# A change to a kernel

A Trainium2 kernel in raw Bass. Each change is traced through the code before it is run; then its result is given, and at the end why.

## The inputs

From the reference program:

~~~python
D_MODEL = 1024
BATCH = 1
SEQ = 256
DEPTH = 2
N_A = DEPTH // 2
N_B = DEPTH - N_A
D_FF = 2816
D_RNN = 1280
N_GATE_BLOCKS = 5
GATE_BW = D_RNN // N_GATE_BLOCKS
CONV_WIDTH = 4
LRU_C = 8.0
N_HEADS = 16
HEAD_DIM = D_MODEL // N_HEADS
DILATION_PAIRS = ((128, 1), (512, 4), (2048, 16))
N_GROUPS = len(DILATION_PAIRS)
DEEPNORM_ALPHA = float((2 * DEPTH) ** 0.25)
DEEPNORM_BETA = float((8 * DEPTH) ** -0.25)
LN_EPS = 1e-5
NEG_INF = -1e30
N_META = 16
CHUNK = 128
PAD = (-N_META) % CHUNK
RET_HEADS = 4
RET_DK = 48
RET_DV = 96
RET_QK = RET_HEADS * RET_DK
RET_W = RET_HEADS * RET_DV
POOL_WINDOWS = (2, 4, 8, 16)
POOL_GROUP = 64
POOL_W = len(POOL_WINDOWS) * POOL_GROUP
FOX_HEADS = 6
FOX_DH = 64
FOX_W = FOX_HEADS * FOX_DH
D_MIX = RET_W + POOL_W + FOX_W
IN_SPLITS = (RET_QK, RET_QK, RET_W, RET_W, POOL_W, FOX_W, FOX_W, FOX_W, FOX_HEADS)
D_IN = sum(IN_SPLITS)
D_FF_2 = -(-8 * D_MODEL // (3 * 256)) * 256
ROPE_BASE = 10000.0
NEG_INF_2 = -1e30
def setup_inputs(seed=0):
    out = dict(first_inputs(seed))
    for name, value in second_inputs(seed + 1).items():
        if name != "x":
            out[name + "_2"] = value
    return out
def setup_inputs(seed=0):
    import zlib
    import numpy as np
    out = dict(_drawn_inputs(seed))
    spreads = {}
    factors = {'rg_conv_b': 5.294,
     'rg_gate_b': 8.0,
     'ln_emb_g_2': 5.212,
     'ln_emb_b_2': 5.05,
     'ret_gn_g_2': 8.0,
     'ln1_g_2': 3.87,
     'ln1_b_2': 3.765,
     'ln2_g_2': 4.111,
     'ln2_b_2': 3.903}
    for name, (base, spread) in spreads.items():
        noise = np.random.default_rng([zlib.crc32(name.encode()), seed]).standard_normal(out[name].shape)
        drawn = base * np.exp(spread * noise) if base else spread * noise
        out[name] = __import__('jax').numpy.asarray(drawn.astype(out[name].dtype))
    for name, factor in factors.items():
        out[name] = (out[name] * factor).astype(out[name].dtype)
    return out
~~~

## The kernel

This version passes the check below. Parts that the changes do not touch are left out, as marked.

~~~python
import numpy as np
import concourse.bass as bass
from concourse import mybir
P = 128
D = 1024
KD = D // P
SEQ = 256
META = 16
TOK = SEQ + META
FF = 2816
KF = FF // P
HALF_F = KF // 2
# ... lines 13 to 20 left out
H_PARTS = ((0, 5), (5, 8), (8, 10))
# ... lines 22 to 29 left out
TOKEN_TILES = (slice(0, P), slice(P, SCORES))
# ... lines 31 to 44 left out
CENTRE_OF = [c for c, (first, end) in enumerate(CENTRE_PARTS) for _ in range(first, end)]
# ... lines 46 to 59 left out
MIX_SLOT = {t: s for s, t in enumerate(MIX_ORDER)}
# ... lines 61 to 86 left out
class Stage:
    def __init__(self, name, chunks, tiles, units):
        self.name, self.chunks, self.tiles, self.units = name, chunks, tiles, units
        self.cols = tiles * P
        self.n0 = self.u0 = 0
def plan():
# ... lines 93 to 99 left out
    n, u = 0, SLOTS
    for st in s:
        st.n0, st.u0 = n, u
        n += st.chunks
        u += st.units
    for a, b in zip(s, s[1:]):
        a.next = b
    s[-1].next = None
    return s
def build(nc, x_in, meta_in, par_in, con_in, bias_in, con2_in, poolw_in, weights, out):
    fp32, fp32r = mybir.dt.float32, mybir.dt.float32r
    ALU, ACT = mybir.AluOpType, mybir.ActivationFunctionType
    AX = mybir.AxisListType
    stages = plan()
    by_name = {st.name: st for st in stages}
    first = -(-nc.sbuf_base // 32) * 32
    slab_bytes = nc.sbuf_usable_end - first - 64
    slab = nc.sbuf_tensor("slab", [P, slab_bytes // 4], fp32)
    slab.__enter__()
    cursor = [first]
    def place(name, free, dtype=fp32):
        t = nc.alloc_sbuf_tensor_at(name, [P, *free], dtype, offset=cursor[0])
        cursor[0] += -(-4 * int(np.prod(free)) // 32) * 32
        assert cursor[0] <= first + slab_bytes, name
        return t
    raw = [place(f"raw{i}", [CHUNK]) for i in range(SLOTS)]
    whi = [place(f"whi{i}", [CHUNK], fp32r) for i in range(SLOTS)]
    wlo = [place(f"wlo{i}", [CHUNK], fp32r) for i in range(SLOTS)]
    x_split = place("x_split", [2, KD, TOK], fp32r)
    x_hi, x_lo = x_split[:, 0], x_split[:, 1]
    ax = place("ax", [KD, TOK])
    r_at = cursor[0]
# ... lines 132 to 137 stand in the diff
    h_hi, h_lo = h_split[:, 0], h_split[:, 1]
    con = place("con", [3 * P])
    ident, ones_d, ones_head = con[:, 0:P], con[:, P:2 * P], con[:, 2 * P:3 * P]
    par = place("par", [N_PAR])
    ab = place("ab", [N_LN * KD])
    eps = place("eps", [1])
    sums = place("sums", [2, TOK])
    msq = place("msq", [3])
    var_t = place("var_t", [3])
    std_t = place("std_t", [3])
    rstd_t = place("rstd_t", [3])
    spare = place("spare", [1])
    frow = place("frow", [2, TOK])
    sgate = place("sgate", [2, TOK])
    prod = place("prod", [2, TOK])
    spc = place("spc", [KR])
    nspc = place("nspc", [KR])
    lser = place("lser", [5, KR])
    mix_at = cursor[0]
    uc = place("uc", [KR, SEQ])
    dec = place("dec", [KR, SEQ])
    tnh = place("tnh", [KR, SEQ])
    ybr = place("ybr", [KR, SEQ])
    cursor[0] = mix_at
    kT = place("kT", [KD, SEQ])
    v_tok = place("v_tok", [2, D])
    qT = place("qT", [2, GROUPS, SEQ])
    dist = place("dist", [GROUPS, SCORES])
    s_even = place("s_even", [2, GROUPS, SCORES])
# ... lines 167 to 172 left out
    cursor[0] = hhi_at + KD * TOK * 4
    s_odd = place("s_odd", [2, GROUPS, SCORES])
    assert cursor[0] <= hlo_at
    s_pair = (s_even, s_odd)
    cursor[0] = mix_at
# ... lines 178 to 183 left out
    cursor[0] = sq_at
    upad = place("upad", [2, CONV - 1 + SEQ])
    a2 = place("a2", [KR // 2, SEQ])
    cursor[0] = sq_at
    small = place("small", [2, 2, SEQ])
    whole = place("whole", [2, 2, SEQ])
    cursor[0] = sq_at
    osb = place("osb", [RET_HEADS, TOK])
    vf_at = cursor[0]
# ... lines 193 to 197 left out
    assert cursor[0] <= hhi_at
    cursor[0] = vf_at
    vr = place("vr", [3, TOK])
    cursor[0] = r_at
# ... lines 202 to 205 left out
    cursor[0] = hhi_at + MIX_K * TOK * 4
# ... lines 207 to 209 left out
    assert cursor[0] <= hlo_at
    cursor[0] = hlo_at + MIX_K * TOK * 4
    c_parts = place("c_parts", [TOK], fp32r)
    rot_in_at = cursor[0]
    rot_in = place("rot_in", [4, TOK])
    rtmp = place("rtmp", [2, TOK])
    rot_at = cursor[0]
    rot = place("rot", [4, TOK])
    assert cursor[0] <= hlo_at + KF * TOK * 4
    cursor[0] = rot_at
    sqh = place("sqh", [RET_HEADS, TOK])
    cursor[0] = rot_in_at
    vr_tok = place("vr_tok", [3, RET_HEADS * RET_DV])
    assert cursor[0] <= rot_at
# ... lines 224 to 226 left out
    def sem(name):
        s = nc.semaphore(name)
        sems.append(s)
        return s.__enter__()
    x_landed = [sem(f"x_landed{i}") for i in range(2)]
    par_landed = sem("par_landed")
    inputs_in = sem("inputs_in")
    zeros = sem("zeros")
    bias_landed = sem("bias_landed")
    con2_landed = sem("con2_landed")
    raw_landed = [sem(f"raw_landed{i}") for i in range(SLOTS)]
    w_hi_done = sem("w_hi_done")
    w_lo_done = sem("w_lo_done")
    chunk_used = sem("chunk_used")
    acc_free = sem("acc_free")
    x_hi_done = sem("x_hi_done")
    x_ready = sem("x_ready")
    ax_done = sem("ax_done")
    gate_done = sem("gate_done")
    small_out = sem("small_out")
    gate_whole = sem("gate_whole")
    up_whole = sem("up_whole")
    prod_done = sem("prod_done")
    half_added = sem("half_added")
    h_hi_done = sem("h_hi_done")
    h_ready = sem("h_ready")
    mean_done = sem("mean_done")
    shift_done = sem("shift_done")
    shifted = sem("shifted")
    ax_shifted = sem("ax_shifted")
# ... lines 257 to 263 stand in the diff
    var_ready = sem("var_ready")
    std_done = sem("std_done")
    rstd_done = sem("rstd_done")
    spread = sem("spread")
    xn_done = sem("xn_done")
    y_done = sem("y_done")
    out_landed = sem("out_landed")
    dve_step = sem("dve_step")
    act_step = sem("act_step")
    ser_e = sem("ser_e")
    spc_done = sem("spc_done")
    u_raw = sem("u_raw")
    pad_zero = sem("pad_zero")
    conv_done = sem("conv_done")
    u_hi_done = sem("u_hi_done")
    u_ready = sem("u_ready")
    tanh_done = sem("tanh_done")
    iu_done = sem("iu_done")
    dec_done = sem("dec_done")
    a2_done = sem("a2_done")
    v_arg = sem("v_arg")
    v_root = sem("v_root")
    gelu_done = sem("gelu_done")
    rg_prod = sem("rg_prod")
    rg_hi = sem("rg_hi")
    rg_ready = sem("rg_ready")
    vT_done = sem("vT_done")
    v_copied = sem("v_copied")
    round_scored = sem("round_scored")
# ... lines 293 to 331 left out
    block = block_guard.__enter__()
# ... lines 333 to 346 left out
    def ahead(st, i, j):
        cols = st.cols
        if isinstance(i, int) and SLOTS * i + j + AHEAD >= st.chunks:
            if st.next is None:
                return None
            cols = st.next.cols
        return *at(st, i, j + AHEAD), cols
    def early_split(st, i, j):
        return (st.name == "o" or st.name.startswith("mixo")) and isinstance(i, int) and SLOTS * i + j < 2
# ... lines 356 to 358 left out
    norm_no = {name: n for n, (name, _, _) in enumerate(norms)}
    version, versions = {"start": 0}, 1
    for name, _, kind in norms:
# ... lines 362 to 364 left out
    tok0 = lambda T: TOK - T
    x_of = {}
    now = "start"
    for st in stages:
        x_of[st.name] = version[now]
        if st.name in norm_no:
            now = st.name if st.name in version else "emb"
    tokens = {st.name: SEQ if st.n0 < by_name["mix0"].n0 or st.n0 > by_name["mix1"].n0 else TOK for st in stages}
    h_at = lambda st: META if st.name == "mixo1" else 0
    token_starts = lambda T: [tok0(T) + min(t * P, T - P) for t in range(-(-T // P))]
    two_banks = lambda s: s % 2
    round_bank = lambda n, e: 2 + 2 * (n % 2) + e
    mix_evicted = lambda st, kind, n: st.u0 + MIX_SLOT[kind, n] + 1
# ... lines 378 to 380 left out
    carry = slice(LOGIT_ROW - HD, LOGIT_ROW - HD + LOGIT_ROWS)
    norm_stages = [x[0] for x in norms if x[0] != "emb"]
    behind_norm = {a.next.name for a in stages if a.name in norm_no and a.next}
    acc = lambda bank, T: ps[:, bank, 0:T]
    two_parts = lambda st: st.name[:-1] in ("in", "out") and tokens[st.name] == SEQ
    part = lambda bank, n: ps[:, bank, SEQ * n:SEQ * (n + 1)]
    halves_added = {f: sum(KD - 1 for g in range(f) if tokens[f"out{g}"] == SEQ) for f in range(6)}
    pairs_apart = {f: sum(KF for g in range(f) if tokens[f"in{g}"] == SEQ) for f in range(6)}
    h_base = [KF * f for f in range(6)]
    @block.sync
    def _(sp):
        def load(st, i, j, first=False):
            n, slot, _ = at(st, i, j)
            if not first:
                sp.wait_ge(w_lo_done, n - SLOTS + 1)
            sp.dma_start(raw[slot][:, 0:st.cols], weights[st.name][SLOTS * i + j]).then_inc(raw_landed[slot], 16)
        for st in stages:
            start = 0
            if st.n0 == 0:
                for j in range(SLOTS):
                    load(st, 0, j, first=True)
                    if j < 2:
                        half = slice(KD // 2 * j, KD // 2 * (j + 1))
                        sp.dma_start(r[:, half, META:TOK], x_in[:, half, :]).then_inc(x_landed[j], 16)
                    if j == 1:
                        sp.dma_start(par[:, :], par_in).then_inc(par_landed, 16)
                sp.dma_start(con[:, :], con_in).then_inc(inputs_in, 16)
                sp.dma_start(r[:, :, 0:META], meta_in).then_inc(inputs_in, 16)
                start = 1
            if st.name == "in1":
                sp.wait_ge(rg_ready, len(H_PARTS))
                sp.dma_start(dist[:, :, :], bias_in).then_inc(bias_landed, 16)
            if st.name == "in3":
                sp.wait_ge(at_ready, PAIRS)
                for j in range(SLOTS):
                    load(st, 0, j)
                    part = slice(N_B * j // SLOTS, N_B * (j + 1) // SLOTS)
                    sp.dma_start(con2[:, part], con2_in[:, part]).then_inc(con2_landed, 16)
                sp.dma_start(poolw[:, :, :, ], poolw_in).then_inc(con2_landed, 16)
                start = 1
            full = st.chunks // SLOTS
            if full - start > 1:
                with sp.Fori(start, full) as i:
                    for j in range(SLOTS):
                        load(st, i, j)
            else:
                full = start
            for s in range(SLOTS * full, st.chunks):
                load(st, s // SLOTS, s % SLOTS)
        for k in range(KD):
            sp.wait_ge(y_done, KD + k + 1)
            sp.dma_start(out[:, k, :], r[:, k, META:TOK]).then_inc(out_landed, 16)
        sp.wait_ge(out_landed, 16 * KD)
    @block.tensor
    def _(pe):
        def products(slot, tile, hi, lo, bank, T, start, stop, rows=P):
            w = slice(tile * P, (tile + 1) * P)
# ... lines 438 to 440 left out
        def wide_products(slot, tile, split, bank, start, stop):
            w = slice(tile * P, (tile + 1) * P)
            nc.tensor.matmul(ps[:, bank, :], whi[slot][:, w], split, start=start, stop=False)
            return nc.tensor.matmul(part(bank, 0), wlo[slot][:, w], split[:, 0], start=False, stop=stop)
        def x_tile(k, T):
            return x_hi[:, k, tok0(T):TOK], x_lo[:, k, tok0(T):TOK]
        def x_products(st, slot, k, bank):
            T = tokens[st.name]
            if two_parts(st):
                return wide_products(slot, k, x_split[:, :, k, tok0(T):TOK], bank, k == 0, k == KD - 1)
            return products(slot, k, *x_tile(k, T), bank, T, k == 0, k == KD - 1)
        def from_x(st, i, j, bank, behind, arriving=False):
            n, slot, _ = at(st, i, j)
# ... lines 454 to 468 left out
        def all_from_x(st, behind):
            pe.wait_ge(acc_free, st.u0)
            if st.n0:
                first_chunks(st)
            else:
                for j in range(FIRST):
                    from_x(st, 0, j, j, st.u0, arriving=True)
# ... lines 476 to 478 left out
        def from_h(st, i, j, tiles, ready=None, begun=None):
            first = isinstance(i, int) and i == 0
            todo = [k for k in range(tiles) if not (begun and first and k in begun[j])]
            if len(todo) == tiles:
                pe.wait_ge(acc_free, SLOTS * i + (st.u0 + j - 3))
                pe.wait_ge(w_lo_done, at(st, i, j)[0] + 1)
            for n, k in enumerate(todo):
                if ready and j == 0 and first:
# ... lines 487 to 490 left out
        def h_products(st, i, j, k, start, stop):
            T = tokens[st.name]
            t = slice(h_at(st), h_at(st) + T)
            rows = RET_DV if st.name.startswith("mixo") and k < RET_HEADS else P
            return products(at(st, i, j)[1], k, h_hi[0:rows, k, t], h_lo[0:rows, k, t], j, T, start, stop, rows)
        def begin(st, j, k, first=0):
            if k == first:
                pe.wait_ge(acc_free, st.u0)
                pe.wait_ge(w_lo_done, st.n0 + j + 1)
            h_products(st, 0, j, k, k == first, False)
        def keep_warm(count):
            for _ in range(count):
                nc.tensor.matmul(acc(7, SEQ), h_hi[:, 0, 0:P], h_hi[:, 0, 0:SEQ], start=True, stop=True)
        def shift(st, i, j):
            if isinstance(i, int) and i == 0 and j == (2 if st.chunks == 2 * KD else 1):
                T = tokens[st.name]
                pe.wait_ge(inputs_in, 32)
                pe.wait_ge(acc_free, st.u0 + 1)
                nc.tensor.matmul(acc(7, T), ones_d, r[:, 0, tok0(T):TOK], start=True, stop=True).then_inc(shift_done, 1)
        def ffn(f):
            st = by_name[f"in{f}"]
            all_from_x(st, lambda i, j: 2 * i + (st.u0 + j // 2 - 1))
            so = by_name[f"out{f}"]
            T = tokens[so.name]
            def half(i, j):
                n, slot, _ = at(so, i, j)
                if j % 2 == 0:
                    pe.wait_ge(acc_free, 2 * i + (so.u0 + j // 2 - 1))
                pe.wait_ge(w_lo_done, n + 1)
                for t in range(HALF_F):
# ... lines 521 to 523 left out
                    if two_parts(so) and not (isinstance(i, int) and 4 * i + j >= so.chunks - 2):
# ... lines 525 to 530 left out
        def layer_norm(name):
            n = norm_no[name]
            T = norms[n][1]
            t = slice(tok0(T), TOK)
            starts = token_starts(T)
            started = []
            def means(tile, first=False, last=False):
                return nc.tensor.matmul(acc(4, T), ones_d, tile[:, t], start=first, stop=last)
            def token_means(tile, col, last=False):
                for m, c in enumerate(starts):
# ... lines 541 to 544 left out
            if name == "emb":
# ... lines 546 to 549 left out
                ins.then_inc(mean_done, 1)
                pe.wait_ge(emb_squares, 1)
                ins = token_means(sums[:, 1, :], 4, True)
            else:
                pe.wait_ge(sums_done, norm_stages.index(name) + 1)
                token_means(sums[:, 0, :], 0)
                token_means(sums[:, 1, :], 4)
                pe.wait_ge(acc_free, by_name[name].u0 + by_name[name].units)
                token_means(r[:, KD - 1, :], 0)
                pe.wait_ge(sq_done, KD * (n + 1))
                ins = token_means(sq[:, KD - 1, :], 4, True)
            ins.then_inc(stat_done, 1)
            if name == "emb":
                keep_warm(6)
            else:
                if n:
                    pe.wait_ge(xc_done, CENTRES * n)
                means(sums[:, 0, :], first=True)
                means(r[:, KD - 1, :], last=True).then_inc(mean_done, 1)
            pe.wait_ge(rstd_done, n + 1)
            for m, c in enumerate(starts):
# ... lines 571 to 574 left out
        def recurrent():
            st, so = by_name["rg"], by_name["rg_out"]
            pe.wait_ge(acc_free, st.u0)
            first_chunks(st)
            dense = [s for s, (kind, _) in enumerate(RG_ORDER) if kind != "gate"]
            for s in range(FIRST, st.chunks):
                kind, b = RG_ORDER[s]
                i, j = s // SLOTS, s % SLOTS
                if kind != "gate":
                    c = dense.index(s)
                    from_x(st, i, j, c % 4, st.u0 + (dense[c - 4] + 1 if c >= 4 else 0))
                    continue
                n, slot, _ = at(st, i, j)
                pe.wait_ge(w_lo_done, n + 1)
                if b:
                    pe.wait_ge(acc_free, st.u0 + RG_ORDER.index(("gate", b - 1)) + 1)
# ... lines 591 to 601 left out
            def ready(k):
                for n, (first, _) in enumerate(H_PARTS):
                    if k == first:
                        pe.wait_ge(rg_ready, n + 1)
            steps(pe, so.chunks, lambda i, j: from_h(so, i, j, KR, ready=ready, begun=(early, early, (), ())))
        def keys_values():
            st = by_name["kv"]
            all_from_x(st, lambda i, j: SLOTS * i + (st.u0 + j - 3))
            pe.wait_ge(acc_free, st.u0 + st.units)
            for t in range(2):
                for m in range(KD):
                    last = nc.tensor.transpose(ps[:, 4 + 2 * t + m // 4, (m % 4) * P:(m % 4 + 1) * P],
                                               sq[:, m, t * P:(t + 1) * P], ident)
            last.then_inc(vT_done, 1)
        def attention():
            st = by_name["q"]
            pe.wait_ge(acc_free, st.u0)
            pe.wait_ge(v_copied, 4)
            def query(s):
                if s == 0:
                    first_chunks(st)
                if s >= FIRST:
                    from_x(st, s // SLOTS, s % SLOTS, two_banks(s), st.u0 + s - 1)
            def scores(n):
                hp, g = n // GROUPS, n % GROUPS
                pe.wait_ge(acc_free, st.u0 + n + 1)
                if n >= 2:
                    pe.wait_ge(round_biased, n - 1)
                for queries, keys in ((slice(0, P), slice(0, P)), (slice(P, SEQ), slice(0, SEQ))):
                    for e in range(2):
                        rows = slice(HD * e, HD * (e + 1))
# ... lines 633 to 656 left out
            so = by_name["o"]
# ... lines 658 to 687 left out
        def hybrid(l):
            st = by_name[f"mix{l}"]
            pe.wait_ge(acc_free, st.u0)
            pe.wait_ge(con2_landed, 16 * (SLOTS + 1))
            f0 = FOX_HEADS * l
            def tile(s):
                if s == 0:
                    first_chunks(st)
                if s >= FIRST:
                    from_x(st, s // SLOTS, s % SLOTS, mix_bank(s), st.u0 + max(0, s - (3 if s < 6 else 1)))
            def token_tiles(t):
                return slice(QT_AT[t], QT_AT[t] + QT[t])
            def fox_scores(pair):
# ... lines 701 to 715 left out
                for q in range(3):
                    for h in heads:
                        rows = slice(HD * (h % 2), HD * (h % 2 + 1))
                        nc.tensor.matmul(out(h, q), qf[rows, pair, token_tiles(q)], kf[rows, pair, 0:FOX_COLS[q]],
                                         start=q != 1, stop=False, skip_group_check=True)
                for q in range(3):
                    for h in heads:
                        rows = slice(HD * (h % 2), HD * (h % 2 + 1))
# ... lines 724 to 764 left out
            def ret_scores():
                pe.wait_ge(rot_done, 4 * (l + 1))
                for k in range(3):
                    for half in range(2):
                        for h in range(RET_HEADS):
                            rows = slice(32 * h, 32 * h + 32)
# ... lines 771 to 775 left out
            def ret_values(h):
# ... lines 777 to 779 left out
                by_values(o, vr_tok, slice(RET_DV * h, RET_DV * (h + 1)), decayed(h)).then_inc(ret_o, 1)
# ... lines 781 to 840 left out
            so = by_name[f"mixo{l}"]
# ... lines 842 to 846 left out
                else:
                    pe.wait_ge(at_ready, PAIRS + 3 * l + k - (RET_HEADS + 2) + 1)
            for n, k in enumerate(BEGIN_ORDER):
                if n == 2:
                    fox_values(2)
                ready(k)
                for j in range(2):
                    begin(so, j, k, BEGIN_ORDER[0])
            early = BEGIN_ORDER
            steps(pe, so.chunks, lambda i, j: from_h(so, i, j, MIX_K, ready=ready, begun=(early, early, (), ())))
        pe.wait_ge(zeros, 1)
        for _ in range(8):
            nc.tensor.matmul(acc(7, SEQ), sums[:, 0, 0:P], sums[:, 0, 0:SEQ], start=True, stop=True)
        ffn(0)
        layer_norm("out0")
        recurrent()
        layer_norm("rg_out")
        ffn(1)
        layer_norm("out1")
        keys_values()
        ffn(2)
        layer_norm("out2")
        attention()
        layer_norm("o")
        ffn(3)
        layer_norm("out3")
        layer_norm("emb")
        for l in range(LAYERS_2):
            hybrid(l)
# ... lines 876 to 904 stand in the diff
        def link(ins):
            own[0] += 1
            ins.then_inc(act_step, 1)
            act.wait_ge(act_step, own[0])
        def round_chunk(n, slot, rnd, cols, count=1):
            act.wait_ge(raw_landed[slot], 16 * rnd + 16)
            if not isinstance(n, int) or n >= SLOTS:
                act.wait_ge(chunk_used, n - SLOTS + 1)
            nc.scalar.activation(whi[slot][:, 0:cols], raw[slot][:, 0:cols], ACT.Copy).then_inc(w_hi_done, count)
        def next_chunk(st, i, j, count=1):
            a = ahead(st, i, j)
            if a:
                round_chunk(*a, count)
        def round_ahead(st, i, j, count=1):
            if early_split(st, i, j):
                return
            if st.name in behind_norm and isinstance(i, int) and i == 0:
                if j < 2:
                    next_chunk(st, i, j + 2)
                n, t = last_norm
                for k in range((0, 0, 2, 5)[j], (0, 2, 5, KD)[j]):
                    nc.scalar.activation(ax[:, k, t], r[:, k, t], ACT.Identity, scale=ALPHA,
                                         bias=ab[:, KD * n + k:KD * n + k + 1]).then_inc(ax_done, 1)
            else:
                next_chunk(st, i, j, count)
        last_norm = []
        def before_norm(st):
            nc.scalar.activation(spare[:, :], eps[:, :], ACT.Sqrt)
            if st.next:
                round_chunk(*ahead(st.next, 0, 0))
# ... lines 935 to 948 left out
        def ffn(f):
            st = by_name[f"in{f}"]
            T = tokens[st.name]
# ... lines 952 to 954 left out
            def step(i, j):
                round_ahead(st, i, j)
                if f == 0 and isinstance(i, int) and i and j % 2:
                    first_ax(j // 2)
                if two_parts(st):
                    b = j // 2
                    if j == 2 or (j == 0 and not (isinstance(i, int) and i == 0)):
# ... lines 962 to 965 left out
                        act.wait_ge(gate_whole, 2 * i + (pairs_apart[f] + b + 1))
                        nc.scalar.activation(sgate[:, b, 0:T], whole[:, b, 0, :], ACT.Silu).then_inc(gate_done, 1)
                elif j % 2 == 0:
                    act.wait_ge(chunk_used, SLOTS * i + (st.n0 + j + 1))
                    act.wait_ge(acc_free, 2 * i + (st.u0 + j // 2 - 1))
                    nc.scalar.activation(sgate[:, j // 2, 0:T], acc(j, T), ACT.Silu).then_inc(gate_done, 1)
            steps(act, st.chunks, step, start=1)
            if two_parts(st):
                round_product(st.chunks // SLOTS, -1)
            so = by_name[f"out{f}"]
            def out_step(i, j):
                round_ahead(so, i, j)
                if j % 2:
                    if isinstance(i, int) and SLOTS * i + j == so.chunks - 1:
                        before_norm(so)
                    square(so, 2 * i, j // 2)
            steps(act, so.chunks, out_step, start=1)
        def square(st, i, j):
            T = tokens[st.name]
            t = slice(tok0(T), TOK)
            if isinstance(i, int) and i + j == 0:
                return
            if isinstance(i, int) and i + j == 1:
                act.wait_ge(shifted, norm_stages.index(st.name) + 1)
                nc.scalar.activation(sq[:, 0, t], r[:, 0, t], ACT.Square).then_inc(sq_done, 1)
            act.wait_ge(acc_free, i + (st.u0 + j + 1))
            nc.scalar.activation(sq[:, i + j, t], r[:, i + j, t], ACT.Square).then_inc(sq_done, 1)
        def squares(st):
# ... lines 994 to 1003 stand in the diff
            n = norm_no[name]
            _, T, kind = norms[n]
            t = slice(tok0(T), TOK)
            nt = len(token_starts(T))
            if name == "emb":
                for k in range(KD):
                    act.wait_ge(xc_done, CENTRES * n + CENTRE_OF[k] + 1)
                    nc.scalar.activation(sq[:, k, :], r[:, k, :], ACT.Square).then_inc(sq_done, 1)
            act.wait_ge(stat_done, n + 1)
            if name == "emb":
                nc.scalar.activation(std_t[:, 0:nt], ps[:, 5, 4:4 + nt], ACT.Sqrt, bias=eps[:, 0:1]).then_inc(std_done, 1)
            else:
                ns = norm_stages.index(name)
                nc.scalar.activation(msq[:, 0:nt], ps[:, 5, 0:nt], ACT.Square).then_inc(msq_done, 1)
                act.wait_ge(var_ready, ns + 1)
                nc.scalar.activation(std_t[:, 0:nt], var_t[:, 0:nt], ACT.Sqrt, bias=eps[:, 0:1]).then_inc(std_done, 1)
            nxt = None if name == "out3" else by_name["out3" if name == "emb" else name].next
            if nxt:
                round_chunk(*ahead(nxt, 0, 1))
            b = lambda k: par[:, C_B + KD * n + k:C_B + KD * n + k + 1]
            for k in range(KD):
                act.wait_ge(xn_done, KD * n + k + 1)
                if kind == "x":
                    nc.scalar.activation(x_hi[:, k, t], r[:, k, t], ACT.Identity, bias=b(k)).then_inc(x_hi_done, 1)
                else:
                    nc.scalar.activation(r[:, k, t], r[:, k, t], ACT.Identity, bias=b(k)).then_inc(y_done, 1)
            last_norm[:] = n, t
        def recurrent():
            st = by_name["rg"]
# ... lines 1033 to 1046 left out
            def root(half):
                c = slice(5 * half, 5 * half + 5)
                act.wait_ge(v_arg, half + 1)
                nc.scalar.activation(tnh[:, c, :], tnh[:, c, :], ACT.Sqrt).then_inc(v_root, 1)
            def gelu(part):
                first, end = H_PARTS[part]
                act.wait_ge(acc_free, st.u0 + RG_ORDER.index(("y", end - 1)) + 1)
                nc.scalar.activation(ybr[:, first:end, :], ybr[:, first:end, :], ACT.Gelu_apprx_tanh).then_inc(gelu_done, 1)
            def round_result(part):
                first, end = H_PARTS[part]
                act.wait_ge(rg_prod, part + 1)
                nc.scalar.activation(h_hi[:, first:end, 0:SEQ], dec[:, first:end, :], ACT.Copy).then_inc(rg_hi, 1)
            act.wait_ge(pad_zero, 1)
            for s, (kind, m) in enumerate(RG_ORDER):
# ... lines 1061 to 1065 left out
                if s and RG_ORDER[s - 1][0] == "gate":
                    b = RG_ORDER[s - 1][1]
                    act.wait_ge(spc_done, 1)
                    act.wait_ge(acc_free, st.u0 + s)
# ... lines 1070 to 1104 left out
            squares(by_name["rg_out"])
        def keys_values():
            st = by_name["kv"]
            for s in range(2 * KD):
                round_ahead(st, s // SLOTS, s % SLOTS)
                act.wait_ge(chunk_used, st.n0 + s + 1)
                dst = kT[:, s, :] if s < KD else sq[:, s - KD, 0:SEQ]
# ... lines 1112 to 1117 left out
        def attention():
            st = by_name["q"]
# ... lines 1120 to 1126 left out
            def exps(a):
# ... lines 1128 to 1130 left out
                for t, cols in enumerate(TOKEN_TILES):
# ... lines 1132 to 1144 left out
            for s in range(Q_TILES + 7):
# ... lines 1146 to 1157 left out
                if s in (Q_TILES + 3, Q_TILES + 5):
                    next_chunk(by_name["o"], 0, (s - Q_TILES) // 2 - 1)
                if s < Q_TILES:
                    query_tile(s)
            squares(by_name["o"])
        def hybrid(l):
            st = by_name[f"mix{l}"]
            f0 = FOX_HEADS * l
            lr = slice(LOGIT_ROW, LOGIT_ROW + LOGIT_ROWS)
# ... lines 1167 to 1194 left out
            def exps(h):
# ... lines 1196 to 1199 left out
                for q, (c, n, m) in enumerate(zip(FOX_AT, FOX_COLS, QT)):
# ... lines 1201 to 1203 left out
            def copy_transposed(h):
# ... lines 1205 to 1207 left out
                for k in range(3):
                    c = slice(KEY_AT[k], KEY_AT[k] + KEY_COLS[k])
# ... lines 1210 to 1220 left out
            hd = slice(0, RET_DV)
# ... lines 1222 to 1225 left out
            for s in range(WIN_TILES):
# ... lines 1227 to 1231 left out
                if s == 11:
                    for n, h in enumerate(RET_ORDER):
# ... lines 1234 to 1270 left out
            next_chunk(by_name[f"mixo{l}"], 0, 0)
            round_output(2)
            next_chunk(by_name[f"mixo{l}"], 0, 1)
            squares(by_name[f"mixo{l}"])
# ... lines 1275 to 1294 left out
    @block.vector
    def _(dve):
        own = [0]
        def link(ins):
            own[0] += 1
            ins.then_inc(dve_step, 1)
            dve.wait_ge(dve_step, own[0])
        V = nc.vector
        f = lambda ap: ap.bitcast(fp32)
        def rest_of_chunk(n, slot, rnd, cols):
            dve.wait_ge(w_hi_done, n + 1)
            V.tensor_tensor(wlo[slot][:, 0:cols], raw[slot][:, 0:cols], f(whi[slot][:, 0:cols]),
                            ALU.subtract).then_inc(w_lo_done, 1)
        def rest_ahead(st, i, j):
            if early_split(st, i, j):
                return
            if st.name in behind_norm and isinstance(i, int) and i == 0:
# ... lines 1312 to 1314 left out
            a = ahead(st, i, j)
            if a:
                rest_of_chunk(*a)
        def log1p(part, e, s, s2, p):
            if part == 0:
                link(V.tensor_scalar(s, e, 2.0, None, ALU.add))
# ... lines 1321 to 1325 left out
            else:
                for odd in ((15, 13), (11, 9), (7, 5), (3,))[part - 2]:
                    link(V.scalar_tensor_tensor(p, p, 1.0 / odd, s2, ALU.add, ALU.mult))
        def start():
            V.memset(sums[:, :, :], 0.0).then_inc(zeros, 1)
            link(V.memset(eps[:, :], LN_EPS))
            dve.sem_inc(acc_free, SLOTS)
            rest_of_chunk(0, 0, 0, stages[0].cols)
            for k in range(KD):
# ... lines 1335 to 1337 left out
                if k == 1:
                    rest_of_chunk(1, 1, 0, stages[0].cols)
        def parameters(part):
# ... lines 1341 to 1344 left out
            if part == 3:
                link(V.scalar_tensor_tensor(s, p, 1.0, s, ALU.add, ALU.mult))
                link(V.tensor_scalar(s2, par[:, C_LAM:C_LAM + KR], -1.0, 0.0, ALU.mult, ALU.max))
                link(V.scalar_tensor_tensor(s, s, 2.0, s2, ALU.mult, ALU.add))
                link(V.tensor_scalar(nspc[:, :], s, -8.0, None, ALU.mult))
                V.tensor_scalar(spc[:, :], s, 8.0, None, ALU.mult).then_inc(spc_done, 1)
        def ffn(fn):
            st = by_name[f"in{fn}"]
            T = tokens[st.name]
# ... lines 1354 to 1358 left out
            def step(i, j):
                rest_ahead(st, i, j)
                if fn == 0 and isinstance(i, int) and i:
                    parameters(j)
                if two_parts(st):
                    b = j // 2
                    if j == 2 or (j == 0 and not (isinstance(i, int) and i == 0)):
                        rest_of_product(i, b - 1)
                    dve.wait_ge(small_out, SLOTS * i + (2 * pairs_apart[fn] + j + 1))
                    ins = V.tensor_tensor(whole[:, b, j % 2, :], part(j, 0), small[:, b, j % 2, :], ALU.add)
# ... lines 1369 to 1372 left out
                    dve.wait_ge(acc_free, 2 * i + (st.u0 + b + 1))
                    dve.wait_ge(gate_done, 2 * i + (KF * fn + b + 1))
                    V.tensor_tensor(prod[:, b, 0:T], sgate[:, b, 0:T], whole[:, b, 1, :], ALU.mult).then_inc(prod_done, 1)
                elif j % 2:
# ... lines 1377 to 1379 left out
                    dve.wait_ge(gate_done, 2 * i + (KF * fn + b + 1))
                    V.tensor_tensor(prod[:, b, 0:T], sgate[:, b, 0:T], acc(j, T), ALU.mult).then_inc(acc_free, 1)
                    dve.wait_ge(acc_free, 2 * i + (st.u0 + b + 1))
                    V.tensor_copy(h_hi[:, p, 0:T], prod[:, b, 0:T]).then_inc(h_hi_done, 1)
                    dve.wait_ge(h_hi_done, 2 * i + (h0 + b + 1))
                    V.tensor_tensor(h_lo[:, p, 0:T], prod[:, b, 0:T], f(h_hi[:, p, 0:T]),
                                    ALU.subtract).then_inc(h_ready, 1)
            steps(dve, st.chunks, step, start=1)
            if two_parts(st):
                rest_of_product(st.chunks // SLOTS, -1)
            so = by_name[f"out{fn}"]
            def out_step(i, j):
                rest_ahead(so, i, j)
                if j % 2:
                    add_tile(so, 2 * i, j // 2, j // 2, SLOTS * i + (so.n0 + j + 1), 0.5 if fn < 4 else 1.0)
            steps(dve, so.chunks, out_step, start=1)
        def add_tile(st, i, j, bank, chunks_used, scale):
            T = tokens[st.name]
            t = slice(tok0(T), TOK)
            m = i + j
            first = isinstance(i, int) and m == 0
            last = isinstance(i, int) and m == KD - 1
            def less_shift(tile, signal):
                return V.scalar_tensor_tensor(tile, acc(7, T), float(-KD), tile, ALU.mult, ALU.add).then_inc(signal, 1)
            if first:
                dve.wait_ge(ax_done, KD * (x_of[st.name] + 1))
            if isinstance(i, int) and m == 1:
                dve.wait_ge(shift_done, norm_stages.index(st.name) + 1)
                less_shift(r[:, 0, t], shifted)
# ... lines 1409 to 1422 stand in the diff
                add_tile(st, SLOTS * i, j, j, SLOTS * i + (st.n0 + j + 1), 1.0)
            steps(dve, st.chunks, step)
        def layer_norm(name):
            n = norm_no[name]
            _, T, kind = norms[n]
            t = slice(tok0(T), TOK)
            nt = len(token_starts(T))
            def centre(c):
                k, end = CENTRE_PARTS[c]
                mean = acc(4, T).unsqueeze(1).broadcast_to([P, end - k, T])
                V.tensor_tensor(r[:, k:end, t], r[:, k:end, t], mean, ALU.subtract).then_inc(xc_done, 1)
            if name == "emb":
                dve.wait_ge(mean_done, n + 1)
                for c in range(CENTRES):
                    centre(c)
                for k in range(2, KD, 2):
                    dve.wait_ge(sq_done, KD * n + k + 2)
                    link(V.tensor_tensor(sq[:, 0:2, :], sq[:, 0:2, :], sq[:, k:k + 2, :], ALU.add))
                V.tensor_tensor(sums[:, 1, :], sq[:, 0, :], sq[:, 1, :], ALU.add).then_inc(emb_squares, 1)
            else:
                ns = norm_stages.index(name)
                dve.wait_ge(msq_done, ns + 1)
                V.tensor_tensor(var_t[:, 0:nt], ps[:, 5, 4:4 + nt], msq[:, 0:nt], ALU.subtract).then_inc(var_ready, 1)
            dve.wait_ge(std_done, n + 1)
            V.reciprocal(rstd_t[:, 0:nt], std_t[:, 0:nt]).then_inc(rstd_done, 1)
            if name != "emb":
                dve.wait_ge(mean_done, n + 1)
                centre(0)
            dve.wait_ge(spread, n + 1)
            v = version.get(name, 0)
            for k in range(KD + 1):
# ... lines 1454 to 1459 left out
                if k and kind == "x":
                    c = C_B + KD * n + k - 1
                    dve.wait_ge(x_hi_done, KD * v + k)
                    V.scalar_tensor_tensor(x_lo[:, k - 1, t], r[:, k - 1, t], par[:, c:c + 1], f(x_hi[:, k - 1, t]),
                                           ALU.add, ALU.subtract).then_inc(x_ready, 1)
            if name != "out3":
                nxt = by_name["out3" if name == "emb" else name].next
                if nxt:
                    rest_of_chunk(*ahead(nxt, 0, 1))
        def recurrent():
            st = by_name["rg"]
# ... lines 1471 to 1474 left out
            def convolve(m):
                dve.wait_ge(u_raw, m + 1)
                dve.wait_ge(acc_free, st.u0 + RG_ORDER.index(("u", m)) + 1)
                for j in range(CONV - 1):
                    ins = V.scalar_tensor_tensor(uc[:, m, :], upad[:, m % 2, j:j + SEQ],
                                                 par[:, C_CW + j * KR + m:C_CW + j * KR + m + 1], uc[:, m, :], ALU.mult, ALU.add)
# ... lines 1481 to 1483 left out
            def gate_input(b):
                dve.wait_ge(acc_free, st.u0 + RG_ORDER.index(("gate", b)) + 1)
                c = slice(2 * b, 2 * b + 2)
                V.tensor_tensor(uc[:, c, :], uc[:, c, :], ybr[:, c, :], ALU.mult).then_inc(iu_done, 1)
            def root_argument(half):
                c = slice(5 * half, 5 * half + 5)
                dve.wait_ge(a2_done, half + 1)
                V.scalar_tensor_tensor(tnh[:, c, :], a2[:, :, :], 1.0, tnh[:, c, :], ALU.add, ALU.mult).then_inc(v_arg, 1)
            def scan(half):
                c = slice(5 * half, 5 * half + 5)
                dve.wait_ge(v_root, half + 1)
                link(V.tensor_tensor(uc[:, c, :], uc[:, c, :], tnh[:, c, :], ALU.mult))
                for m in range(5 * half, 5 * half + 5):
                    V.tensor_tensor_scan(tnh[:, m, :], dec[:, m, :], uc[:, m, :], 0.0, ALU.mult, ALU.add).then_inc(dve_step, 1)
                    own[0] += 1
            def product(part):
                c = slice(*H_PARTS[part])
                dve.wait_ge(dve_step, own[0])
                dve.wait_ge(gelu_done, part + 1)
                V.tensor_tensor(dec[:, c, :], tnh[:, c, :], ybr[:, c, :], ALU.mult).then_inc(rg_prod, 1)
            def rest_of_result(part):
                first, end = H_PARTS[part]
                dve.wait_ge(rg_hi, part + 1)
                V.tensor_tensor(h_lo[:, first:end, 0:SEQ], dec[:, first:end, :], f(h_hi[:, first:end, 0:SEQ]),
                                ALU.subtract).then_inc(rg_ready, 1)
            for s, (kind, m) in enumerate(RG_ORDER):
                if (kind, m) in RG_VECTOR:
                    n, slot, rnd, cols = ahead(st, s // SLOTS, s % SLOTS)
# ... lines 1512 to 1539 left out
            add_to_ax(by_name["rg_out"])
        def keys_values():
            st = by_name["kv"]
            steps(dve, st.chunks, lambda i, j: rest_ahead(st, i, j), start=1)
        def attention():
            st = by_name["q"]
            def rest(s):
                rest_ahead(st, s // SLOTS, s % SLOTS)
            def bias_max(n):
# ... lines 1549 to 1553 left out
                for e in range(2):
                    for t, cols in enumerate(TOKEN_TILES):
                        ins = V.tensor_tensor_reduce(s_pair[b][:, e, g, cols], ps[:, round_bank(n, e), cols], dist[:, g, cols],
                                                     -head_slope(2 * hp + e), 3e38, ALU.add, ALU.min, nmax_g[:, b, e, t, g:g + 1])
# ... lines 1558 to 1561 left out
            def sum_groups(a):
# ... lines 1563 to 1567 left out
                link(V.tensor_tensor(s[:, e, 1, :], s[:, e, 1, :], s[:, e, 2, :], ALU.add))
                for t, cols in enumerate(TOKEN_TILES):
                    ins = V.tensor_tensor_reduce(s[:, e, 0, cols], s[:, e, 0, cols], s[:, e, 1, cols], rden[:, b, e, t:t + 1], 0.0,
                                                 ALU.add, ALU.add, total[:, b, e, t:t + 1])
# ... lines 1572 to 1576 left out
            for s in range(Q_TILES + 7):
# ... lines 1578 to 1587 left out
                if s in (Q_TILES + 3, Q_TILES + 5):
                    rest_of_chunk(*ahead(by_name["o"], 0, (s - Q_TILES) // 2 - 1))
            add_to_ax(by_name["o"])
        def hybrid(l):
            st = by_name[f"mix{l}"]
            f0 = FOX_HEADS * l
            lr = slice(LOGIT_ROW, LOGIT_ROW + LOGIT_ROWS)
# ... lines 1595 to 1597 left out
            def cumulative_logits(part):
# ... lines 1599 to 1604 left out
                if part == 7:
                    link(V.tensor_copy(c_parts[lr, :], frow[lr, 1, :]))
                    link(V.scalar_tensor_tensor(c_parts[lr, :], f(c_parts[lr, :]), con2[lr, B_LO:B_LO + 1], frow[lr, 1, :],
                                                ALU.mult, ALU.add))
                    V.tensor_copy(c_parts[carry, :], f(c_parts[lr, :])).then_inc(c_done, 1)
                    return
                link(V.scalar_tensor_tensor(s, p, 1.0, s, ALU.add, ALU.mult))
                link(V.tensor_scalar(s2, sgate[lr, 0, :], 0.0, None, ALU.min))
                link(V.scalar_tensor_tensor(s, s, -2.0, s2, ALU.mult, ALU.add))
                link(V.tensor_tensor_scan(frow[lr, 1, :], con2[lr, B_ONE:B_ONE + TOK], s, 0.0, ALU.mult, ALU.add))
            def mask_max(h):
# ... lines 1616 to 1623 left out
                for q, at in enumerate(((bank, 0), (bank, FOX_AT[1]), (bank + 1, 0))):
                    c, n, m = FOX_AT[q], FOX_COLS[q], QT[q]
                    ins = V.tensor_tensor_reduce(s_fox[0:m, h % 3, c:c + n], ps[0:m, at[0], at[1]:at[1] + n],
                                                 con2[0:m, B_MASK + c:B_MASK + c + n], -1.0, 3e38, ALU.add, ALU.min,
# ... lines 1628 to 1630 left out
                dve.sem_inc(nmax_done, 1)
            def normalise(h):
# ... lines 1633 to 1635 left out
                for q, (c, n, m) in enumerate(zip(FOX_AT, FOX_COLS, QT)):
# ... lines 1637 to 1643 left out
            def rotate(which):
# ... lines 1645 to 1647 left out
                for half, (p, q, op) in enumerate(((cos, sin, ALU.subtract), (sin, cos, ALU.add))):
# ... lines 1649 to 1653 left out
            def pool(part):
                dve.wait_ge(acc_free, mix_evicted(st, "pool", 1))
                end = POOL_PAD + TOK
                both = slice(0, 2)
                tok = slice(POOL_PAD, end)
# ... lines 1659 to 1663 left out
                link(V.tensor_tensor(w_a[:, both, 1:end], up[:, both, 1:end], up[:, both, 0:end - 1], ALU.add))
                link(V.tensor_tensor(w_b[:, both, 3:end], w_a[:, both, 3:end], w_a[:, both, 1:end - 2], ALU.add))
                link(V.tensor_tensor(w_a[:, 1, 7:end], w_b[:, 1, 7:end], w_b[:, 1, 3:end - 4], ALU.add))
                link(V.tensor_tensor(w_b[:, 1, 15:end], w_a[:, 1, 15:end], w_a[:, 1, 7:end - 8], ALU.add))
                half = P // 2
                for m in range(2):
                    V.tensor_copy(w_b[0:half, m, tok], w_a[0:half, m, tok]).then_inc(dve_step, 1)
                    own[0] += 1
                dve.wait_ge(dve_step, own[0])
            def decay(h):
# ... lines 1674 to 1676 left out
                for k in range(3):
                    at = slice(KEY_AT[k], KEY_AT[k] + KEY_COLS[k])
# ... lines 1679 to 1681 left out
            hd = slice(0, RET_DV)
            def centre_values():
                dve.wait_ge(vt2_done, 2 * l + 1)
                by_head = lambda tile: tile.rearrange("p (h d) -> p h d", h=RET_HEADS)
                for t in range(3):
                    ins = V.tensor_reduce(v_sum[0:QT[t], t, :], by_head(ps[0:QT[t], 2 + t, 0:FOX_W]), AX.X, ALU.add, negate=True)
                link(ins)
                for t in range(3):
                    n = QT[t]
                    less = v_sum[0:n, t, :].unsqueeze(2).broadcast_to([n, RET_HEADS, RET_DV])
                    ins = V.scalar_tensor_tensor(by_head(vr_tok[0:n, t, :]), less, 1.0 / RET_DV, by_head(ps[0:n, 2 + t, 0:FOX_W]),
                                                 ALU.mult, ALU.add)
# ... lines 1694 to 1778 left out
            rest_of_chunk(*ahead(by_name[f"mixo{l}"], 0, 0))
            rest_of_output(2)
            rest_of_chunk(*ahead(by_name[f"mixo{l}"], 0, 1))
            add_to_ax(by_name[f"mixo{l}"])
# ... lines 1783 to 1807 left out
def constants():
# ... lines 1809 to 1816 left out
    for g, (window, dilation) in enumerate(DILATIONS):
# ... lines 1818 to 1824 left out
    for h in range(FOX_HEADS):
        for row in (LOGIT_ROW, LOGIT_ROW - HD):
            c2[[row + h, row + FOX_HEADS + h], B_SEL + h * P:B_SEL + (h + 1) * P] = -1.0
# ... lines 1828 to 1846 left out
    for n, w in enumerate(POOL_WINDOWS):
        rows = slice(64 * (n % 2), 64 * (n % 2) + 64)
# ... lines 1849 to 1880 left out
def kernel(**inputs):
# ... lines 1882 to 1921 left out
    for l in range(LAYERS_2):
        for n in range(len(POOL_WINDOWS)):
            s = slice(64 * (n % 2), 64 * (n % 2) + 64)
# ... lines 1925 to 1939 left out
~~~

## The check

Each version is built for the chip and then run in the instruction-level simulator with its race detector on. The run must end, and the outputs must be finite and agree with the reference within bounds. A version can fail by a data race, a semaphore race, a deadlock, NaN or inf, wrong values, a read of memory that it has not written, or a refusal by the build. The simulator fills memory that was never written with NaN and refuses most reads of bytes that still belong to an earlier tile. The race detector takes semaphore waits and drains, with what follows from them, as order. Queue order serves between TensorE's matmuls and transposes, except in the row-tile case below; on another engine it does not order a compute instruction's write after an earlier compute instruction's read, whatever the distance. It also counts as data races, when nothing orders them, two engines on one PSUM bank and 32-partition quadrant, reads included; two matmuls from different row tiles of one tiling mode into one bank and quadrant; and two Pool instructions in which different Q7 cores both read or both write the same 16 partitions, the cores being counted from each operand's start partition. A wait on an engine's compute instruction covers its earlier compute instructions. Most reads of SBUF or PSUM bytes last written under another tensor's name are refused, padding included.

## Change 1, to the kernel above

~~~diff
--- before.py
+++ after.py
@@ -132,6 +132,8 @@
     r = place("r", [KD, TOK])
     sq_at = cursor[0]
     sq = place("sq", [KD, TOK])
+    r_sq = nc.alloc_sbuf_tensor_at("r_sq", [P, 2, KD, TOK], fp32, offset=r_at)
+    assert sq_at == r_at + 4 * KD * TOK
     hhi_at = cursor[0]
     hlo_at = hhi_at + KF * TOK * 4
     h_split = place("h_split", [2, KF, TOK], fp32r)
@@ -257,7 +259,6 @@
     xc_done = sem("xc_done")
     emb_squares = sem("emb_squares")
     sums_done = sem("sums_done")
-    pool_step = sem("pool_step")
     stat_done = sem("stat_done")
     msq_done = sem("msq_done")
     sq_done = sem("sq_done")
@@ -876,29 +877,6 @@
             layer_norm(f"mixo{l}")
             ffn(4 + l)
             layer_norm(f"out{4 + l}")
-    @block.gpsimd
-    def _(pool):
-        own = [0]
-        def add(row, t, a, b):
-            own[0] += 1
-            if own[0] > 2:
-                pool.wait_ge(pool_step, own[0] - 2)
-            nc.gpsimd.tensor_tensor(sums[:, row, t], a, b, ALU.add).then_inc(pool_step, 1)
-        for ns, name in enumerate(norm_stages):
-            st, T = by_name[name], tokens[name]
-            t = slice(tok0(T), TOK)
-            n = norm_no[name]
-            if n:
-                pool.wait_ge(stat_done, n)
-                pool.wait_ge(mean_done, n)
-            pool.wait_ge(shifted, ns + 1)
-            for m in range(1, KD - 1):
-                pool.wait_ge(acc_free, st.u0 + m + 1)
-                add(0, t, r[:, 0, t] if m == 1 else sums[:, 0, t], r[:, m, t])
-                pool.wait_ge(sq_done, KD * n + m + 1)
-                add(1, t, sq[:, 0, t] if m == 1 else sums[:, 1, t], sq[:, m, t])
-            pool.wait_ge(pool_step, own[0])
-            pool.sem_inc(sums_done, 1)
     @block.scalar
     def _(act):
         own = [0]
@@ -994,10 +972,10 @@
             def step(i, j):
                 m = SLOTS * i + j
                 round_ahead(st, i, j)
+                if m:
+                    square(st, 0, m - 1)
                 if m == st.chunks - 1:
                     before_norm(st)
-                if m:
-                    square(st, 0, m - 1)
             steps(act, st.chunks, step)
             square(st, 0, st.chunks - 1)
         def layer_norm(name):
@@ -1409,14 +1387,22 @@
             if not first:
                 less_shift(ax[:, m, t], ax_shifted)
                 dve.wait_ge(ax_shifted, i + ((KD - 1) * norm_stages.index(st.name) + j))
-            if last and st.next:
-                rest_of_chunk(*ahead(st.next, 0, 0))
+            if not first and not (isinstance(i, int) and m == 1):
+                dve.wait_ge(sq_done, i + (KD * norm_no[st.name] + j))
+                ins = V.tensor_tensor(sums[:, :, t], sums[:, :, t], r_sq[:, :, i + (j - 1), t], ALU.add)
+                if last:
+                    ins.then_inc(sums_done, 1)
             dve.wait_ge(chunk_used, chunks_used)
             if two_parts(st) and not last:
                 fn = int(st.name[-1])
                 V.scalar_tensor_tensor(ax[:, m, t], part(bank, 1), scale, ax[:, m, t], ALU.mult, ALU.add).then_inc(half_added, 1)
                 dve.wait_ge(half_added, i + (halves_added[fn] + j + 1))
             V.scalar_tensor_tensor(r[:, m, t], acc(bank, T), scale, ax[:, m, t], ALU.mult, ALU.add).then_inc(acc_free, 1)
+            if isinstance(i, int) and m == 1:
+                dve.wait_ge(sq_done, KD * norm_no[st.name] + 1)
+                V.tensor_copy(sums[:, :, t], r_sq[:, :, 0, t])
+            if last and st.next:
+                rest_of_chunk(*ahead(st.next, 0, 0))
         def add_to_ax(st):
             def step(i, j):
                 rest_ahead(st, i, j)
~~~

### Trace

1. The hunks, in order.
 - Allocation: adds the name `r_sq`, [P, 2, KD, TOK], fp32, at `r_at`, lying over the bytes of `r` and `sq`, plus an address assert.
 - Semaphores: drops `pool_step`.
 - GpSimd block: removed. It wrote `sums` and incremented `sums_done`.
 - Scalar `squares`: `square(st, 0, m - 1)` now precedes `before_norm(st)`.
 - Vector `add_tile`: `rest_of_chunk(*ahead(st.next, 0, 0))` moves to the end. A copy into `sums` is added at m = 1 and an add at m = 2..7. The add at m = 7 increments `sums_done`.

2. Does the assert hold? `r` takes KD*TOK*4 = 8*272*4 = 8704 bytes. That is 272*32, so `place` adds no padding. `sq_at` = `r_at` + 8704, as asserted. Plane 0 of `r_sq` is `r`, plane 1 is `sq`. The view ends where `sq` ends, and no space is added.

3. Are the sums complete? At m = 1 the copy takes tile 0. At m = 2 the add takes index i + (j-1) = 1, at m = 4 index 3, and at m = 7 index 6. The total covers tiles 0..6. The removed code summed 0 with 1..6, the same set. `token_means(r[:, KD - 1, :], 0)` and its `sq` counterpart supply tile 7. In the register loop of `out`, the trip i = 1 passes 2*i = 2, giving indices 1 and 2. No index is negative.

4. Removed waits. The Pool block waited on `stat_done`, `mean_done`, `shifted`, `acc_free`, `sq_done` and `pool_step`. Could Vector overwrite `sums` before TensorE finished reading it for the previous norm? In the non-emb norms Vector waits `mean_done, n + 1`. That increment is on the last `means` matmul, after the `sums` reads. For emb, `sums[:, 1, :]` is read before `stat_done`; Scalar's `std_done` follows `stat_done`, and Vector waits on `std_done`. For the first norm, the warm-up matmuls read `sums`; Vector's `chunk_used` wait is on later TensorE instructions and covers them. Closed.

5. Vector after Vector on `sums`. The DRAIN does not make a same-engine read-after-write safe, as the Trainium skill's VectorE page says. Is there a wait between the m = 1 copy and the m = 2 add? At m = 2, `less_shift(ax[:, m, t], ax_shifted)` is issued after the copy, and `dve.wait_ge(ax_shifted, 7*ns + 2)` follows it. A wait on an engine's compute instruction covers its earlier compute instructions, so the copy has finished. The same wait at m = 3..7 covers the previous add.

6. Are the operands of those reads finished? Tile m-1 of `r` was written by Vector before the `ax_shifted` wait of step m. Tile m-1 of `sq` is awaited by `sq_done` >= KD*n + m: at m = 2 the value is KD*n + 2, squares 0 and 1. For the m = 1 copy, tile 0 of `r` was written by `less_shift(r[:, 0, t], shifted)`. The wait `sq_done` >= KD*n + 1 is met by Scalar's square 0, itself behind `shifted`, so that write is ordered too. No data race is found here.

7. Deadlock question for `squares`. At m = 1 Vector has already incremented `acc_free` for r[1] when it waits for square 0. Scalar runs square 0 in step 2, after `round_ahead(st, 0, 2)`, which waits only for loads and earlier chunk uses. At m = 7 Vector waits for 7 squares. Scalar now issues `square(st, 0, 6)` before `before_norm`, and r[6] is already done. No cycle appears.

8. Same question for `out`. `before_norm(so)` precedes `square` at the last step there, but that square is tile 7, while Vector waits only for squares 0..6. Square 6 comes from the preceding odd j. The late `rest_of_chunk` is issued after r[7] and needs `w_hi_done` from `before_norm`, so it waits on nothing that it blocks. The definition of `steps` is left out, but existing tests of `last` already need a Python-int last trip, so `sums_done` gets its increment.

9. Legality. Both inputs are fp32 in SBUF at partition 0, so they share a quadrant, and the patterns are [P, 2, T]. The copy is likewise plain. VectorE may read and write all of it. Nothing here would be refused by the build.

10. Who writes the bytes of `r_sq` under that name? Every write goes to `r[...]` or `sq[...]`:
 - `less_shift(r[:, 0, t], shifted)`
 - `V.scalar_tensor_tensor(r[:, m, t], ...)`
 - `nc.scalar.activation(sq[:, 0, t], ...)`
 - the sync loads into `r`

No printed line writes `r_sq`. It is not a slice of a shared tensor, as `x_hi, x_lo = x_split[:, 0], x_split[:, 1]` is; `alloc_sbuf_tensor_at("r_sq", ...)` creates a separate name, while `r` and `sq` come from their own `place` calls. The check refuses most reads of bytes last written under another tensor's name.

11. First such read: stage `out0`, m = 1, `V.tensor_copy(sums[:, :, t], r_sq[:, :, 0, t])`. With T = 256, plane 0 was last written as `r` by `less_shift`, and plane 1 as `sq` by Scalar's Square. The values would be right, yet both belong to other names. This step is reached on every schedule, since steps 7 and 8 found no block before it.

12. Weighing. Arithmetic, ordering and progress hold in the printed lines. The one fault is ownership of the bytes read through `r_sq`, certain at the first layer norm's running sum. The forecast is a refused read of bytes that still belong to `r` and `sq`, before any output is compared.

Verdict before the run: it reads memory that it has not written, or goes out of bounds (chance of passing: 10 in 100).

### Result

The version read memory that it had not written, or went out of bounds.

~~~text
RuntimeError: Attempt to read data for sbuf tensor r_sq_65 (id: 23) accessed memory that's potentially conflicting with
  - r_63 (line 121, 
~~~

## Trying a fix

Steps 10 and 11 found it: the message, cut after "line 121", names `r_sq_65` as the tensor read and `r_63` as a holder of its bytes. One placed tensor must own both planes, with `r` and `sq` as slices, like `x_split`.

~~~diff
--- before.py
+++ after.py
@@ -130,9 +130,7 @@
     ax = place("ax", [KD, TOK])
     r_at = cursor[0]
-    r = place("r", [KD, TOK])
-    sq_at = cursor[0]
-    sq = place("sq", [KD, TOK])
-    r_sq = nc.alloc_sbuf_tensor_at("r_sq", [P, 2, KD, TOK], fp32, offset=r_at)
-    assert sq_at == r_at + 4 * KD * TOK
+    r_sq = place("r_sq", [2, KD, TOK])
+    r, sq = r_sq[:, 0], r_sq[:, 1]
+    sq_at = r_at + 4 * KD * TOK
     hhi_at = cursor[0]
     hlo_at = hhi_at + KF * TOK * 4
~~~

Writes through `r` and `sq` now carry the name `r_sq`, so the paired reads own their bytes. The space stays 17408 bytes and `sq_at` keeps its address. `h_hi` already shows such slices in use. Risks are a left-out line that needs a tensor rather than a slice, a conservative overlap test where `small` and `whole` share the `sq` bytes, or a hidden race. The printed waits order the sums, so passing is likely. Chance of passing: 84 in 100.

The patched version passed the check.

The pass confirms that one name over both planes ends the refusal; the version was not run on a chip. The patch only quiets the check, since addresses, waits and instructions stay as they were. It keeps the whole change and replaces the address assert by a definition. "One placed tensor must own both planes" is too strong: a separate copy and a separate add for each of `r` and `sq`, each read under its own name, would also end the refusal (not run), giving up the paired access.

## Why change 1 failed

The rule comes from the check: most reads of SBUF or PSUM bytes last written under another tensor's name are refused, whatever their values. Before the change, the Pool block read each tile through `r[...]` or `sq[...]`, the names that had written it. The code shows the new reads ordered behind the writes by `shifted`, `sq_done` and `ax_shifted`. Only the checker objects; a chip would read the same values (not run).

The trace in hindsight. The forecast was right, and by the true cause; steps 10 and 11 decided it.

Recounted: 8704 bytes per plane; indices 1, 3 and 6 at m = 2, 4 and 7; waits of 7*ns + 2 on `ax_shifted` and KD*n + 2 on `sq_done` at m = 2. One sentence of step 10 is false: "Every write goes to `r[...]` or `sq[...]`" overlooks the tensors placed at `sq_at`, for example `whole`, which Vector writes in `ffn`. The step's conclusion stands, since none of them is `r_sq` either.

Step 8 leaned on `steps`, whose body is left out. The patched version keeps the moved waits, the order of squares and the sums, so its pass settles the doubts of steps 3 to 9 for the simulator.

To carry over. When a change adds a second tensor name over bytes in use, check which name last wrote each byte before the first read through it. Slices of one allocation share a name; a separate allocation at the same offset does not.
